# A change to a kernel

A Trainium2 kernel in raw Bass. Each change is traced through the code before it is run; then its result is given, and at the end why.

## The inputs

From the reference program:

~~~python
D_MODEL = 1024
BATCH = 1
SEQ = 512
DEPTH = 1
CHUNK = 64
EPS = 1e-6
NEG = -1e30
SWA_HEADS = 8
SWA_KV_HEADS = 2
SWA_HEAD_DIM = 64
SWA_WINDOW = 128
SWA_WINDOW_CHUNKS = SWA_WINDOW // CHUNK
MLA_HEADS = 8
MLA_Q_RANK = 256
MLA_KV_RANK = 128
MLA_NOPE_DIM = 64
MLA_ROPE_DIM = 32
MLA_V_DIM = 64
MLA_Q_BLOCK = 128
ROPE_THETA = 10000.0
SWA_Q_COLS = SWA_HEADS * SWA_HEAD_DIM
SWA_KV_COLS = SWA_KV_HEADS * SWA_HEAD_DIM
IN_COLS = SWA_Q_COLS + 2 * SWA_KV_COLS + MLA_Q_RANK + MLA_KV_RANK + MLA_ROPE_DIM
D_MIX = SWA_HEADS * SWA_HEAD_DIM + MLA_HEADS * MLA_V_DIM
PEER_HEADS = 8
PEER_N_KEYS = 128
PEER_N_EXPERTS = PEER_N_KEYS * PEER_N_KEYS
PEER_KEY_DIM = 128
PEER_TOPK = 16
PEER_TOKEN_BLOCK = 128
kernel_name = "hybrid_swa_mla_peer_adaln_block"
_drawn_inputs = setup_inputs
def setup_inputs(seed: int = 0) -> dict:
    key = jax.random.key(seed)
    ks = jax.random.split(key, 24)
    f32 = jnp.float32
    L = DEPTH
    def nrm(k, shape, scale):
        return jax.random.normal(k, shape, f32) * scale
    def gain(k, shape):
        return 1.0 + 0.05 * jax.random.normal(k, shape, f32)
    x = jax.random.normal(ks[0], (BATCH, SEQ, D_MODEL), f32)
    c = jax.random.normal(ks[1], (BATCH, D_MODEL), f32)
    positions = (jnp.arange(SEQ, dtype=jnp.int32)[None, :]
                 + jax.random.randint(ks[2], (BATCH, 1), 0, 1024, dtype=jnp.int32))
    return {
        'x': x,
        'c': c,
        'positions': positions,
        'w_ada': nrm(ks[3], (L, D_MODEL, 6 * D_MODEL), 0.5 * D_MODEL ** -0.5),
        'b_ada': nrm(ks[4], (L, 6 * D_MODEL), 0.02),
        'norm1_g': gain(ks[5], (L, D_MODEL)),
        'norm2_g': gain(ks[6], (L, D_MODEL)),
        'w_in': nrm(ks[7], (L, D_MODEL, IN_COLS), D_MODEL ** -0.5),
        'swa_q_norm': gain(ks[8], (L, SWA_HEAD_DIM)),
        'swa_k_norm': gain(ks[9], (L, SWA_HEAD_DIM)),
        'swa_sinks': nrm(ks[10], (L, SWA_HEADS), 1.0),
        'mla_q_a_norm': gain(ks[11], (L, MLA_Q_RANK)),
        'mla_kv_a_norm': gain(ks[12], (L, MLA_KV_RANK)),
        'mla_w_uq': nrm(ks[13], (L, MLA_Q_RANK, MLA_HEADS * (MLA_NOPE_DIM + MLA_ROPE_DIM)), MLA_Q_RANK ** -0.5),
        'mla_w_ukv': nrm(ks[14], (L, MLA_KV_RANK, MLA_HEADS * (MLA_NOPE_DIM + MLA_V_DIM)), MLA_KV_RANK ** -0.5),
        'mla_q_norm': gain(ks[15], (L, MLA_NOPE_DIM + MLA_ROPE_DIM)),
        'mla_k_norm': gain(ks[16], (L, MLA_NOPE_DIM + MLA_ROPE_DIM)),
        'w_out': nrm(ks[17], (L, D_MIX, D_MODEL), D_MIX ** -0.5),
        'peer_w_query': nrm(ks[18], (L, D_MODEL, PEER_HEADS * PEER_KEY_DIM), D_MODEL ** -0.5),
        'peer_sub_keys': nrm(ks[19], (L, PEER_HEADS, 2, PEER_N_KEYS, PEER_KEY_DIM // 2), (PEER_KEY_DIM // 2) ** -0.5),
        'peer_u': nrm(ks[20], (L, PEER_N_EXPERTS, D_MODEL), D_MODEL ** -0.5),
        'peer_v': nrm(ks[21], (L, PEER_N_EXPERTS, D_MODEL), PEER_HEADS ** -0.5),
    }
def setup_inputs(seed=0):
    import zlib
    import numpy as np
    out = dict(_drawn_inputs(seed))
    spreads = {}
    factors = {'norm1_g': 4.591,
     'swa_q_norm': 6.842,
     'swa_k_norm': 7.026,
     'mla_q_a_norm': 8.0,
     'mla_kv_a_norm': 4.289,
     'mla_q_norm': 8.0,
     'mla_k_norm': 8.0,
     'norm2_g': 5.47}
    for name, (base, spread) in spreads.items():
        noise = np.random.default_rng([zlib.crc32(name.encode()), seed]).standard_normal(out[name].shape)
        drawn = base * np.exp(spread * noise) if base else spread * noise
        out[name] = __import__('jax').numpy.asarray(drawn.astype(out[name].dtype))
    for name, factor in factors.items():
        out[name] = (out[name] * factor).astype(out[name].dtype)
    return out
~~~

## The kernel

This version passes the check below. Parts that the changes do not touch are left out, as marked.

~~~python
import concourse.bass as bass
from concourse import mybir
from concourse.alu_op_type import AluOpType as ALU
from contextlib import ExitStack
F32 = mybir.dt.float32
F32R = mybir.dt.float32r
I32 = mybir.dt.int32
U32 = mybir.dt.uint32
ACT = mybir.ActivationFunctionType
X = mybir.AxisListType.X
P = 128
D = 1024
T = 512
KD = D // P
# ... lines 15 to 19 left out
MH, NOPE, ROPE, VD = 8, 64, 32, 64
QK = NOPE + ROPE
# ... lines 22 to 29 left out
PH, NK, KTOP, PD = 8, 128, 16, 64
NT = NK
HB = 4
CH = 512
# ... lines 34 to 37 left out
XR = P // XT
TD = ND * P - XT
SLOTS = PH * KTOP
SU = SLOTS + SLOTS // XR
S0, SEARCH, BUILD, GP, GB = 11, 17, P // (2 * HB), 16, 4
NROWS = 7
# ... lines 44 to 50 left out
def build(nc, xT, c, positions, position_cols, w_ada, b_ada, norm1_g, norm2_g, w_in, swa_q_norm, swa_k_norm,
# ... lines 52 to 54 left out
    with ctx:
        def sem(name):
            return ctx.enter_context(nc.semaphore(name))
        BASE = 16512
        END = 229344
        def region(start, entries):
            out, at = [], start
# ... lines 62 to 69 left out
        (res, ident, ones, iota, cT, b_cols, ada, g1, g2, gs, eps, spent), at0 = region(BASE, [
            ("res", [P, KD, T], F32),
            ("ident", [P, P], F32), ("ones", [P, P], F32), ("iota", [P, P], F32),
            ("cT", [P, KD], F32), ("b_cols", [P, 6 * KD], F32), ("ada", [P, 6 * KD], F32),
            ("g1", [P, KD], F32), ("g2", [P, KD], F32), ("gs", [P, KD], F32), ("eps", [P, 1], F32), ("spent", [P, 3], F32)])
        ring, at1 = region(at0, [(f"ring{i}", [P, KD, CH], F32) for i in range(3)])
        (hT,), at2 = region(at1, [("hT", [P, KD, T], F32)])
        (oT,), _ = region(at1, [("oT", [P, KD, T], F32)])
        (m_late,), _ = region(at0, [("m_late", [P, 2, 2 * MH, QK], F32)])
        (wlo0, whi0, wlo2), _ = region(at0, [("wlo0", [P, KD, CH], F32R), ("whi0", [P, KD, CH], F32R), ("wlo2", [P, KD, CH], F32R)])
        (oTlo,), _ = region(at1, [("oTlo", [P, KD, T], F32R)])
# ... lines 81 to 96 left out
        accs = m2[:].rearrange("p a h d -> p (a h d)")[:, 1024:2048].rearrange("p (a c) -> p a c", a=2)
# ... lines 98 to 111 left out
        (qpT,), _ = region(at1, [("qpT", [P, PH, T], F32)])
        (h2hi, h2lo), at3 = region(at2, [("h2hi", [P, KD, T], F32R), ("h2lo", [P, KD, T], F32R)])
        (y_more,), _ = region(at2, [("y_more", [P, D], F32)])
        (h2T,), at_h = region(at3, [("h2T", [P, KD, T], F32)])
        (skT, rstd2), at_h = region(at_h, [("skT", [P, PH, NK], F32), ("rstd2", [P, T], F32)])
        (whi1,), _ = region(at_h, [("whi1", [P, KD, CH], F32R)])
        (oThi,), _ = region(at2, [("oThi", [P, KD, T], F32R)])
        (sout0, sout1), at_h = region(at_h, [("sout0", [P, 2 * PH, NK], F32), ("sout1", [P, 2 * PH, NK], F32)])
        (sout2,), _ = region(at0, [("sout2", [P, 2 * PH, NK], F32)])
# ... lines 121 to 132 left out
        (wS, E, Ef, E2, wg, aa, cc, spread), at_t = region(at_t, [
            ("wS", [P, P], F32), ("E", [P, SLOTS], U32), ("Ef", [P, SLOTS], F32), ("E2", [P, SU - SLOTS], U32),
            ("wg", [P, SU], F32), ("aa", [P, SU], F32), ("cc", [P, SU], F32), ("spread", [P, XT], F32)])
        at_c = max(at_t, at_a)
        at4 = at_c
        raw, at4 = region(at4, [(f"raw{b}", [P, D], F32) for b in range(3)])
        hi, at4 = region(at4, [(f"hi{b}", [P, D], F32R) for b in range(3)])
        lo, at4 = region(at4, [(f"lo{b}", [P, D], F32R) for b in range(3)])
        act_out, at4 = region(at4, [(f"act_out{b}", [P, TD], F32) for b in range(2)])
        rows, at4 = region(at4, [(f"rows{b}", [P, D], F32) for b in range(3)])
        row_res, _ = region(BASE, [(f"row_res{b}", [P, D], F32) for b in range(4)])
# ... lines 144 to 154 left out
        ps = ctx.enter_context(nc.psum_tensor("ps", [P, 8, 512], F32))
# ... lines 156 to 159 left out
        x1 = nc.dram_tensor("x1", (P, KD, T), F32).ap()
        more = nc.dram_tensor("more", (2, XT, SLOTS), F32).ap()
# ... lines 162 to 166 left out
        chunk_in = [sem(f"chunk_in{i}") for i in range(6)]
# ... lines 168 to 173 left out
        eps_ready = sem("eps_ready")
        sd1 = sem("sd1")
        ada_done = sem("ada_done")
        ada_read = sem("ada_read")
# ... lines 178 to 183 stand in the diff
        z_sb = sem("z_sb")
        z_stat = sem("z_stat")
        z_var = sem("z_var")
        z_sd = sem("z_sd")
# ... lines 188 to 244 left out
        s_in = sem("s_in")
        s_free = sem("s_free")
        eq_ready = sem("eq_ready")
        x_cols = sem("x_cols")
# ... lines 249 to 255 stand in the diff
        spread_ready = sem("spread_ready")
        row_in = [sem(f"row_in{b}") for b in range(NROWS)]
        row_used = sem("row_used")
        aa_gelu = sem("aa_gelu")
        cc_ready = sem("cc_ready")
# ... lines 261 to 266 stand in the diff
        a_out = [sem(f"a_out{b}") for b in range(2)]
        gate_in = [sem(f"gate_in{b}") for b in range(2)]
        act_back = [sem(f"act_back{b}") for b in range(4)]
        c_mul = sem("c_mul")
        c_hi = sem("c_hi")
        c_lo = sem("c_lo")
        y_ps = sem("y_ps")
        y_sb = sem("y_sb")
# ... lines 275 to 278 left out
        weights_of = {"ada": w_ada, "in": w_in, "out": w_out, "query": peer_w_query}
        chunks, slot, place, uses = [], [], {}, [0] * 6
        for kind, j, at in (("ada", 2, 0), ("ada", 3, 1), ("ada", 0, 3), ("ada", 1, 4), ("in", 1, 2), ("in", 2, 0), ("in", 0, 1),
                            ("ada", 4, 3), ("ada", 5, 4), ("ada", 8, 3), ("ada", 9, 4), ("out", 0, 2), ("out", 1, 0),
                            ("ada", 6, 5), ("ada", 7, 5), ("query", 0, 2), ("query", 1, 0), ("ada", 10, 5), ("ada", 11, 5)):
            place[kind, j] = len(chunks)
            chunks.append((kind, weights_of[kind], j, min(CH, weights_of[kind].shape[1] - j * CH)))
            slot.append((at, uses[at]))
            uses[at] += 1
        ada_order = [j for kind, _, j, _ in chunks if kind == "ada"]
        direct = [ada_order[1], ada_order[3]]
        prepared = [j for j in ada_order if j not in direct]
        def acc(j):
            return (accs_late if j in (6, 7, 10, 11) else accs)[:, prepared.index(j) % 2, :]
        def ada_at(col):
# ... lines 294 to 299 stand in the diff
        def chunk(n):
            at = slot[n][0]
            return ring[at][:] if at < 3 else spare[at - 3]
        NSMALL = 11
# ... lines 304 to 326 left out
            return q % 6 if q < 2 * TT else 6
        build_at = {p: S0 + (p - 1) * (SEARCH + BUILD) + SEARCH for p in range(1, TT)}
        search_at = {p: build_at[p] - SEARCH for p in range(1, TT)}
        search_at[0] = 0
# ... lines 331 to 337 stand in the diff
        for p in range(1, TT):
# ... lines 339 to 348 stand in the diff
            return (p - 1) * 2 * BUILD + 2 * i + half
        NGROUPS = 2 * sum(steps_of.values())
        def dense(of, k):
            return of[:, k, 0:TD]
# ... lines 353 to 358 left out
        def _(sp):
            def load_chunk(n):
                at, before = slot[n]
                if before:
                    sp.wait_ge(chunk_used[at], before)
                _, w, j, cols = chunks[n]
                sp.dma_start(chunk(n)[:, :, 0:cols],
                             w[:, j * CH:j * CH + cols].rearrange("(k p) n -> p k n", p=P)).then_inc(chunk_in[at], 16)
            sp.dma_start(cT[:], c).then_inc(c_in, 16)
            sp.dma_start(res[:], xT).then_inc(x_in, 16)
            load_chunk(0)
            load_chunk(1)
            for n in range(2, place["out", 1]):
                load_chunk(n)
            sp.wait_ge(mt_ps, 4 * TT)
            load_chunk(place["out", 1])
            sp.wait_ge(o_sb, NU)
            for n in range(place["ada", 6], place["ada", 10]):
                load_chunk(n)
            sp.wait_ge(mix_ps, KD)
# ... lines 379 to 385 stand in the diff
                sp.dma_start(raw[m % 3][:], src).then_inc(t_in[m % 3], 16)
            load_chunk(place["ada", 10])
            for m in range(2):
                load_tile(m)
            load_chunk(place["ada", 11])
            load_tile(2)
            sp.wait_ge(x1_ready, KD)
            sp.dma_start(x1, res[:]).then_inc(x1_out, 16)
            for p in range(1, TT):
                sp.wait_ge(s_copied, p + 1)
                sp.dma_start(keys[p], sout[p][:].rearrange("p a n -> p (a n)")).then_inc(s_out[p % 2], 16)
            def send_gates(p, part):
                sp.wait_ge(g_sb, p * 2 * BUILD + 2)
                part_ = slice(part * (NT // GP), (part + 1) * (NT // GP))
                sp.dma_start(gates[p - 1, :, part_, :], stage[:, part_, :]).then_inc(g_out, 16)
            def load_weights(n):
                if n >= 4:
                    sp.wait_ge(c_mul, n - 3)
                if n % GB == 0:
                    b = n // GB
                    sp.dma_start(gate[b % 2][:], gates[:, :, n:n + GB, :].rearrange("a p i t -> p a i t")).then_inc(gate_in[b % 2], 16)
                sp.wait_ge(a_out[n % 2], 16 * (n // 2 + 2))
                sp.dma_start(act_in[n % 4][:], gelus[n]).then_inc(act_back[n % 4], 16)
            for m in range(3, NT + 2):
                load_tile(m)
                for p in range(1, TT):
                    if m == (6 if p == 1 else build_at[p - 1] + 3):
                        sp.wait_ge(s_free, p)
                        sp.wait_ge(s_out[p % 2], 16 * ((p + 1) // 2))
                        sp.dma_start(s[:].rearrange("p a n -> p (a n)"), keys[p]).then_inc(s_in, 16)
# ... lines 416 to 418 left out
                if m == build_at[TT - 1] + 6:
                    sp.wait_ge(more_ready, 1)
                    sp.dma_start(more[0], Ef[P - XT:P, :]).then_inc(more_out, 16)
                    sp.dma_start(more[1], IJW[P - XT:P, 2, :, :].rearrange("p h k -> p (h k)")).then_inc(more_out, 16)
                if m == build_at[TT - 1] + 8:
                    sp.wait_ge(more_out, 32)
                    sp.dma_start(E2[:].bitcast(F32), more[0].rearrange("t (r k) -> (t r) k", r=XR)).then_inc(more_in, 16)
                    sp.dma_start(wg[:, SLOTS:SU], more[1].rearrange("t (r k) -> (t r) k", r=XR)).then_inc(more_in, 16)
                if m == tail_at + 4:
                    sp.wait_ge(oh_used, NGROUPS + 2)
                    sp.wait_ge(g_out, 16 * GP * (ND - 1))
                    for n in range(4):
                        load_weights(n)
            for n in range(NT):
                if n + 2 < NT:
# ... lines 434 to 443 stand in the diff
        def _(pool):
            nc.gpsimd.memset(eps[:], EPS).then_inc(eps_ready, 1)
            nc.gpsimd.memset(ones[:], 1.0).then_inc(const, 1)
            nc.gpsimd.iota(iota[:], pattern=[[1, P]], base=0, channel_multiplier=0,
# ... lines 448 to 452 left out
            def sum_squares(out, squares, ready, done, count):
                for k in range(1, count):
# ... lines 455 to 457 left out
                    nc.gpsimd.tensor_tensor(out, squares[:, 0, :] if k == 1 else out, squares[:, k, :], ALU.add).then_inc(done, 1)
# ... lines 459 to 467 left out
            def low_u(m):
                pool.wait_ge(t_hi, m + 1)
                nc.gpsimd.tensor_tensor(lo[m % 3][:], raw[m % 3][:], hi[m % 3][:].bitcast(F32), ALU.subtract).then_inc(u_lo, 1)
            def gather(g):
                if g == 0:
                    pool.wait_ge(e_ready, 1)
                    pool.wait_ge(x_tok_ready, 1)
                    pool.wait_ge(x1_out, 16)
                if g >= NROWS:
                    pool.wait_ge(row_used, g - NROWS + 1)
                if g == SLOTS:
                    pool.wait_ge(more_in, 32)
                table, slot_ = (u_rows, g) if g < SU else (v_rows, g - SU)
                at = E[:, slot_:slot_ + 1] if slot_ < SLOTS else E2[:, slot_ - SLOTS:slot_ - SLOTS + 1]
                nc.gpsimd.indirect_dma_start(rows[g % NROWS], None, table,
# ... lines 483 to 489 stand in the diff
                    g += 1
            while g < 2 * SU:
                gather(g)
                g += 1
        @block.scalar
        def _(act):
            steps = [0]
            def settled(ins):
                steps[0] += 1
                ins.then_inc(act_step, 1)
                act.wait_ge(act_step, steps[0])
            act.sem_inc(gelu_done, 1)
            act.sem_inc(g_sb, 2)
            for b in range(2):
                act.sem_inc(a_out[b], 16)
# ... lines 505 to 518 left out
            for k in range(KD):
                nc.scalar.activation(hT[:, k, :], res[:, k, :], ACT.Square).then_inc(sq1, 1)
            act.wait_ge(const, 1)
            act.wait_ge(ms1, 1)
# ... lines 523 to 529 stand in the diff
                nc.scalar.activation(hT[:, k, :], hT[:, k, :], ACT.Identity, bias=ada[:, k:k + 1]).then_inc(h_ready, 1)
            act.dma_start(wuq[:], mla_w_uq.rearrange("(k p) n -> p k n", p=P)).then_inc(up_in, 16)
            act.dma_start(wukv[:], mla_w_ukv).then_inc(up_in, 16)
            def copy_z(n, tt):
                q = z_order.index(n) * TT + tt
                cols = chunks[place["in", n]][3]
                act.wait_ge(z_ps, q + 1)
                dst, src = z[:, tt, n * CH:n * CH + cols], ps[:, z_bank(q), 0:cols]
# ... lines 538 to 540 left out
                nc.scalar.activation(dst, src, ACT.Copy).then_inc(z_sb, 1)
# ... lines 542 to 562 left out
            for tt in range(TT):
                act.wait_ge(zt_ps, tt + 1)
                nc.scalar.activation(kcT[:, :, tt * P:(tt + 1) * P], ps[:, tt, :].rearrange("p (g t) -> p g t", g=4),
                                     ACT.Copy).then_inc(zt_sb, 1)
            def copy_projections(tt):
# ... lines 568 to 570 left out
                nc.scalar.activation(mq[:, 512:768], ps[:, 1, 0:256], ACT.Copy).then_inc(up_sb, 1)
                act.wait_ge(up_ps, 2 * tt + 2)
                nc.scalar.activation(kvm[:, tt, :], ps[:, 2:4, :].rearrange("p a b -> p (a b)"), ACT.Copy).then_inc(up_sb, 1)
# ... lines 574 to 585 left out
            def copy_queries(tt):
                act.wait_ge(zq_ps, tt + 1)
                nc.scalar.activation(qTs[:, :, tt * P:(tt + 1) * P], ps[:, tt, :].rearrange("p (g t) -> p g t", g=SG),
                                     ACT.Copy).then_inc(zq_sb, 1)
# ... lines 590 to 623 left out
            def exponentials(u):
                kind, b, _, _ = units[u]
# ... lines 626 to 637 left out
            def copy_pt(u):
                kind, b, _, _ = units[u]
# ... lines 640 to 643 left out
                nc.scalar.activation(pt[:, u % 2, slots_, :], ps[:, 4 + u % 2, :].rearrange("p (s q) -> p s q", q=P)[:, slots_, :],
                                     ACT.Copy).then_inc(pt_sb, 1)
            exponentials(0)
            whi, n = parts["out", 0][0], place["out", 0]
            for u in range(NU):
# ... lines 649 to 651 left out
                if u == 16:
                    act.wait_ge(chunk_in[slot[n][0]], 16 * (slot[n][1] + 1))
# ... lines 654 to 660 left out
                if 24 <= u < 24 + KD // 2:
                    nc.scalar.activation(oThi[:, u - 24, :], oT[:, u - 24, :], ACT.Copy).then_inc(o_hi, 1)
            def high_w(key):
                n = place[key]
                act.wait_ge(chunk_in[slot[n][0]], 16 * (slot[n][1] + 1))
                nc.scalar.activation(parts[key][0][:], chunk(n), ACT.Copy).then_inc(w_hi, 1)
            act.wait_ge(o_sb, NU)
            for k in range(KD // 2, KD):
                nc.scalar.activation(oThi[:, k, :], oT[:, k, :], ACT.Copy).then_inc(o_hi, 1)
            high_w(("out", 1))
            nc.scalar.activation(spent[:, 1:2], eps[:], ACT.Sqrt)
            for k in range(KD):
                act.wait_ge(x1_ready, k + 1)
                nc.scalar.activation(h2T[:, k, :], res[:, k, :], ACT.Square).then_inc(sq2, 1)
# ... lines 675 to 685 left out
            for h in range(PH):
                act.wait_ge(qp_ps, h + 1)
                nc.scalar.activation(qpT[:, h, :], ps[:, h % 4, :], ACT.Copy).then_inc(qp_sb, 1)
            def high(m):
# ... lines 690 to 692 left out
                elif m >= NT + 3:
                    act.wait_ge(y_ps, m - NT - 2)
                nc.scalar.activation(hi[m % 3][:], raw[m % 3][:], ACT.Copy).then_inc(t_hi, 1)
# ... lines 696 to 709 left out
            act.sem_inc(gelu_done, 1)
            def gelu(n):
                act.wait_ge(a_ps, n + 1)
                act.wait_ge(a_out[n % 2], 16 * (n // 2 + 1))
                nc.scalar.activation(act_out[n % 2][:], ps[:, DOT_BANKS[n % 2], 0:TD], ACT.Gelu).then_inc(gelu_done, 1)
                act.wait_ge(gelu_done, n + 3)
                act.dma_start(gelus[n], act_out[n % 2][:]).then_inc(a_out[n % 2], 16)
            def weigh_one_hot(p, i, half):
# ... lines 718 to 721 left out
                for t in range(HB):
                    col = (2 * i + half) * HB + t
                    last = nc.scalar.activation(ohW[half][:, t, :], eqI[:, half, t, :], ACT.Copy, scale=wS[:, col:col + 1])
                last.then_inc(ohw_ready, 1)
            def copy_gates(p, i, half):
                q, col = group(p, i, half), (2 * i + half) * HB
                act.wait_ge(oh_used, q + 3)
                nc.scalar.activation(stage[:, :, col:col + HB],
                                     ps[:, 2 + half, :].rearrange("p (t i) -> p i t", t=HB), ACT.Copy).then_inc(g_sb, 1)
# ... lines 731 to 733 left out
            def high_c(n):
                act.wait_ge(c_mul, n + 1)
                if n >= 4:
                    act.wait_ge(y_ps, n - 3)
                nc.scalar.activation(chi[n % 4][:], cf[n % 2][:], ACT.Copy).then_inc(c_hi, 1)
            high(2)
            for n in range(NT):
                if n >= 1:
                    high(n + 2)
                if n in building:
# ... lines 744 to 749 left out
                    if i == 0 and p >= 2:
                        act.wait_ge(g_out, 16 * GP * (p - 1))
                    for half in range(2):
                        copy_gates(p, i, half)
# ... lines 754 to 760 stand in the diff
                for p in range(TT):
                    if n == search_at[p] + (9 if p == 0 else 14):
                        weights(p)
            for n in range(NT):
# ... lines 765 to 769 left out
        def _(pe):
            def arrived(n):
                at, before = slot[n]
                pe.wait_ge(chunk_in[at], 16 * (before + 1))
            def modulation(j):
                order = prepared.index(j)
                pe.wait_ge(acc_done, order + 1)
                for q in range(CH // P):
                    col = j * (CH // P) + q
                    last = nc.tensor.matmul(ada_at(col), acc(j)[:, q * P:(q + 1) * P],
                                            ones[:, 0:1], start=True, stop=True)
                last.then_inc(ada_done, 1)
            def modulation_row(j):
# ... lines 783 to 795 stand in the diff
            pe.sem_inc(oh_used, 2)
            pe.wait_ge(const, 3)
            pe.wait_ge(c_in, 16)
            pe.wait_ge(sq1_sum, KD - 1)
            nc.tensor.matmul(ps[:, 6, :], ones[:], rstd1, start=True, stop=True).then_inc(ms1, 1)
# ... lines 801 to 806 left out
            def z_tile(n, tt):
                at = place["in", n]
                q = z_order.index(n) * TT + tt
                if tt == 0:
                    arrived(at)
# ... lines 812 to 815 left out
                cols = chunks[at][3]
# ... lines 817 to 824 left out
                if tt == TT - 1:
                    pe.wait_ge(z_ps, q + 1)
                    pe.sem_inc(chunk_used[slot[at][0]], 1)
# ... lines 828 to 846 left out
            def project(tt):
                cols = slice(tt * P, (tt + 1) * P)
# ... lines 849 to 898 left out
            def transposes(u):
                kind, b, _, _ = units[u]
# ... lines 901 to 964 left out
            pe.sem_inc(chunk_used[slot[place["out", 0]][0]], 1)
# ... lines 966 to 973 left out
            pe.sem_inc(chunk_used[slot[place["out", 1]][0]], 1)
# ... lines 975 to 977 left out
            nc.tensor.matmul(ps[:, 5, :], ones[:], h2T[:, KD - 1, :], start=False, stop=True).then_inc(ms2, 1)
# ... lines 979 to 982 left out
            pe.sem_inc(chunk_used[slot[place["query", 0]][0]], 1)
# ... lines 984 to 991 left out
            pe.sem_inc(chunk_used[slot[place["query", 1]][0]], 1)
# ... lines 993 to 1009 left out
            def turn_tokens(part, done):
# ... lines 1011 to 1013 left out
                else:
                    pe.wait_ge(row_used, SLOTS)
                for k in range(KD):
                    cols = slice(k * P, (k + 1) * P)
# ... lines 1018 to 1024 stand in the diff
                    cols = slice(k * P, (k + 1) * P)
                    nc.tensor.matmul(out, hi[n % 3][:, cols], dense(h2hi, k), start=(k == 0), stop=False)
                    nc.tensor.matmul(out, hi[n % 3][:, cols], dense(h2lo, k), start=False, stop=False)
                    last = nc.tensor.matmul(out, lo[n % 3][:, cols], dense(h2hi, k), start=False, stop=(k == KD - 1))
# ... lines 1029 to 1057 left out
            def mix(n):
# ... lines 1059 to 1063 left out
                for d in (1, 2, 3, 6, 7, 4, 5, 0) if n == 0 else range(KD):
                    if n == 0 and d == 7:
                        pe.wait_ge(gelu_done, NT + 1)
                    if n == 0 and d == 4:
                        pe.wait_ge(row_used, SU)
                    if n == 0 and d == 0:
                        pe.wait_ge(gelu_done, NT + 2)
                    cols = slice(d * P, (d + 1) * P)
                    out = ps[:, d, 0:TD]
                    nc.tensor.matmul(out, hi[m % 3][:, cols], chi[n % 4][:], start=(n == 0), stop=False)
                    nc.tensor.matmul(out, hi[m % 3][:, cols], clo[n % 4][:], start=False, stop=False)
                    last = nc.tensor.matmul(out, lo[m % 3][:, cols], chi[n % 4][:], start=False, stop=False)
                last.then_inc(y_ps, 1)
            for n in range(NT - 2):
# ... lines 1078 to 1084 stand in the diff
                    m = NT + n
# ... lines 1086 to 1092 stand in the diff
                nc.tensor.matmul(ps[:, d, TD:ND * P], y_more[:, cols], spread[:], start=True, stop=True).then_inc(y_ps, 1)
        @block.vector
        def _(dve):
            steps = [0]
            def settled(ins):
                steps[0] += 1
                ins.then_inc(dve_step, 1)
                dve.wait_ge(dve_step, steps[0])
            tt_ = nc.vector.tensor_tensor
# ... lines 1102 to 1104 left out
            def modulate(j):
                n = place["ada", j]
                order = prepared.index(j)
                at, before = slot[n]
                dve.wait_ge(chunk_in[at], 16 * (before + 1))
                if order >= 2:
                    dve.wait_ge(ada_done, ada_order.index(prepared[order - 2]) + 1)
                sums = acc(j)
                settled(nc.vector.tensor_scalar(sums, chunk(n)[:, 0, :], cT[:, 0:1], None, ALU.mult))
                for k in range(1, KD):
                    settled(nc.vector.scalar_tensor_tensor(out=sums, in0=chunk(n)[:, k, :], scalar=cT[:, k:k + 1],
                                                           in1=sums, op0=ALU.mult, op1=ALU.add))
                dve.sem_inc(chunk_used[at], 1)
                dve.sem_inc(acc_done, 1)
            def modulation(piece, chunks_done):
                dve.wait_ge(ada_done, chunks_done)
                cols = slice(piece * KD, (piece + 1) * KD)
                settled(tt_(ada[:, cols], ps[:, 3, cols] if piece == 0 else ada_ps[:, cols], b_cols[:, cols], ALU.add))
            dve.wait_ge(c_in, 16)
# ... lines 1124 to 1129 stand in the diff
                                                   op0=ALU.add, op1=ALU.mult))
            for k in range(KD):
                nc.vector.scalar_tensor_tensor(out=hT[:, k, :], in0=res[:, k, :], scalar=gs[:, k:k + 1], in1=rstd1,
                                               op0=ALU.mult, op1=ALU.mult).then_inc(h_scaled, 1)
                if k == 5:
                    modulation(0, 4)
                    dve.sem_inc(shift_ready, 1)
# ... lines 1137 to 1139 left out
            tt_(g_mla[0:QK, 0:1], g_mla[0:QK, 0:1], g_mla[0:QK, 1:2], ALU.mult)
            settled(tt_(g_swa[:, 0, :], g_swa[:, 0, :], g_swa[:, SH, :], ALU.mult))
# ... lines 1142 to 1178 left out
            nc.vector.tensor_scalar(rz[:, :, SH:10], ss[:, :, SH:10], 1.0 / SD, EPS, ALU.mult, ALU.add).then_inc(z_var, 1)
# ... lines 1180 to 1190 left out
            def sum_queries(tt):
                dve.wait_ge(zq_stat, tt + 1)
                nc.vector.tensor_reduce(ss[:, tt, 0:SH], zsq_q.rearrange("p (h d) -> p h d", d=SD), X, ALU.add).then_inc(zq_summed, 1)
                dve.wait_ge(zq_summed, tt + 1)
                nc.vector.tensor_scalar(rz[:, tt, 0:SH], ss[:, tt, 0:SH], 1.0 / SD, EPS, ALU.mult, ALU.add).then_inc(z_var, 1)
            dve.wait_ge(trig_ready, 1)
            def rope(tt):
# ... lines 1198 to 1201 left out
                x1, x2 = m[:, :, NOPE:NOPE + 16], m[:, :, NOPE + 16:QK]
# ... lines 1203 to 1210 left out
                tt_(x2, t2, t0, ALU.add).then_inc(m_roped, 1)
            def sum_heads(tt):
                dve.wait_ge(m_sq, tt + 1)
                settled(nc.vector.tensor_reduce(mss[:], msq, X, ALU.add))
                nc.vector.tensor_scalar(mrz[:], mss[:], 1.0 / QK, EPS, ALU.mult, ALU.add).then_inc(m_var, 1)
            def norm_heads(tt):
# ... lines 1217 to 1219 left out
                tt_(m, m, mrz[:].unsqueeze(2).to_broadcast([P, 2 * MH, QK]), ALU.mult).then_inc(m_ready, 1)
            def norm_queries(tt):
# ... lines 1222 to 1224 left out
                tt_(zh, zh, rz[:, tt, 0:SH].unsqueeze(2).to_broadcast([P, SH, SD]), ALU.mult).then_inc(zqn_ready, 1)
# ... lines 1226 to 1263 left out
            def scale_probs(u):
                kind, b, _, _ = units[u]
# ... lines 1266 to 1273 left out
            def copy_out(u):
                kind, b, sub, j0 = units[u]
                dve.wait_ge(o_ps, u + 1)
                cols = slice(b * P, (b + 1) * P)
# ... lines 1278 to 1292 left out
            def low_w(key, count):
                dve.wait_ge(w_hi, count)
                whi, wlo = parts[key]
                tt_(wlo[:], chunk(place[key]), whi[:].bitcast(F32), ALU.subtract).then_inc(w_split, 1)
# ... lines 1297 to 1306 left out
            for m in range(KD):
                dve.wait_ge(mix_ps, m + 1)
                nc.vector.scalar_tensor_tensor(out=res[:, m, :], in0=ps[:, m % 4, :], scalar=ada[:, 2 * KD + m:2 * KD + m + 1],
                                               in1=res[:, m, :], op0=ALU.mult, op1=ALU.add).then_inc(x1_ready, 1)
# ... lines 1311 to 1316 left out
            def low_h2(k):
                dve.wait_ge(h2_hi, k + 1)
                nc.vector.scalar_tensor_tensor(out=h2lo[:, k, :], in0=h2T[:, k, :],
                                               scalar=ada[:, 3 * KD + k:3 * KD + k + 1],
                                               in1=h2hi[:, k, :].bitcast(F32), op0=ALU.add, op1=ALU.subtract).then_inc(h2_split, 1)
# ... lines 1322 to 1331 left out
            dve.sem_inc(ada_read, 1)
# ... lines 1333 to 1353 left out
            def row_dot(g):
                if g == SLOTS:
                    dve.wait_ge(x_tok_ready, 2)
                dve.wait_ge(row_in[g % NROWS], 16 * (g // NROWS + 1))
                row = rows[g % NROWS]
                nc.vector.scalar_tensor_tensor(out=row, in0=row, scalar=1.0, in1=x_tok, op0=ALU.mult, op1=ALU.mult,
                                               accum_out=aa[:, g:g + 1]).then_inc(row_used, 1)
            def search(p, pause):
# ... lines 1362 to 1366 left out
                dve.sem_inc(s_free, 1)
# ... lines 1368 to 1381 left out
                tt_(eW[:], best[:], best[:, :, 0:1].to_broadcast([P, PH, KTOP]), ALU.subtract).then_inc(best_ready, 1)
# ... lines 1383 to 1406 left out
            def one_hot(p, i, half):
                q, col = group(p, i, half), (2 * i + half) * HB
# ... lines 1409 to 1423 left out
            nc.vector.tensor_reduce(spread[:], ident[:].rearrange("p (t r) -> p t r", r=XR), X, ALU.add).then_inc(spread_ready, 1)
# ... lines 1425 to 1448 left out
            def weigh(n):
# ... lines 1450 to 1460 left out
                tt_(c[:, sent:TD], a[:, sent:TD], stage[:, n, 0:TD - sent], ALU.mult).then_inc(c_mul, 1)
            def low_c(n):
                dve.wait_ge(c_hi, n + 1)
                tt_(clo[n % 4][:], cf[n % 2][:], chi[n % 4][:].bitcast(F32), ALU.subtract).then_inc(c_lo, 1)
            def low_v(n):
                m = NT + n
                dve.wait_ge(t_hi, m + 1)
                tt_(lo[m % 3][:], raw[m % 3][:], hi[m % 3][:].bitcast(F32), ALU.subtract).then_inc(v_lo, 1)
            def row_sum(n):
                g = SU + n
                dve.wait_ge(row_in[g % NROWS], 16 * (g // NROWS + 1))
                dve.wait_ge(cc_ready, 1)
                if n == SLOTS:
                    dve.wait_ge(a_ps, NT)
                row, y = rows[g % NROWS], y_tok if n < SLOTS else y_more
                if n in (0, SLOTS):
                    nc.vector.tensor_scalar(y[:], row, cc[:, n:n + 1], None, ALU.mult).then_inc(row_used, 1)
                else:
                    dve.wait_ge(row_used, g)
                    nc.vector.scalar_tensor_tensor(out=y[:], in0=row, scalar=cc[:, n:n + 1], in1=y[:],
                                                   op0=ALU.mult, op1=ALU.add).then_inc(row_used, 1)
            dve.wait_ge(oh_used, NGROUPS + 2)
# ... lines 1483 to 1492 stand in the diff
            weigh(2)
            low_c(1)
            low_v(0)
            low_c(2)
            low_v(1)
            for n in range(NT):
                if n + 3 < NT:
                    weigh(n + 3)
                if n + 2 < NT:
# ... lines 1502 to 1513 stand in the diff
    import numpy as np
    import concourse.bacc as bacc
    from concourse.bass_utils import run_bass_kernel_spmd as run
    a = {n: np.asarray(v) for n, v in inputs.items()}
    def cols(v):
        return np.ascontiguousarray(v.reshape(-1, P).T)
    sent = {
        "xT": np.ascontiguousarray(a["x"][0].T.reshape(KD, P, T).transpose(1, 0, 2)),
        "c": cols(a["c"][0]),
        "positions": np.ascontiguousarray(a["positions"][0]),
        "position_cols": cols(a["positions"][0]),
        "w_ada": a["w_ada"][0], "b_ada": cols(a["b_ada"][0]),
        "norm1_g": cols(a["norm1_g"][0]), "norm2_g": cols(a["norm2_g"][0]),
# ... lines 1527 to 1546 left out
~~~

## The check

Each version is built for the chip and then run in the instruction-level simulator with its race detector on. The run must end, and the outputs must be finite and agree with the reference within bounds. A version can fail by a data race, a semaphore race, a deadlock, NaN or inf, wrong values, a read of memory that it has not written, or a refusal by the build. The simulator fills memory that was never written with NaN and refuses most reads of bytes that still belong to an earlier tile. The race detector takes semaphore waits and drains, with what follows from them, as order. Queue order serves between TensorE's matmuls and transposes, except in the row-tile case below; on another engine it does not order a compute instruction's write after an earlier compute instruction's read, whatever the distance. It also counts as data races, when nothing orders them, two engines on one PSUM bank and 32-partition quadrant, reads included; two matmuls from different row tiles of one tiling mode into one bank and quadrant; and two Pool instructions in which different Q7 cores both read or both write the same 16 partitions, the cores being counted from each operand's start partition. A wait on an engine's compute instruction covers its earlier compute instructions. Most reads of SBUF or PSUM bytes last written under another tensor's name are refused, padding included.

## Change 1, to the kernel above

~~~diff
--- before.py
+++ after.py
@@ -178,6 +178,7 @@
         ada_row = sem("ada_row")
         ada_row_sb = sem("ada_row_sb")
         shift_ready = sem("shift_ready")
+        half_done = sem("half_done")
         h_scaled = sem("h_scaled")
         h_ready = sem("h_ready")
         z_ps = sem("z_ps")
@@ -249,7 +250,7 @@
         x_tok_ready = sem("x_tok_ready")
         e_ready = sem("e_ready")
         x1_out = sem("x1_out")
-        x1_in = sem("x1_in")
+        x1_in = [sem(f"x1_in{b}") for b in range(2)]
         more_ready = sem("more_ready")
         more_out = sem("more_out")
         more_in = sem("more_in")
@@ -261,6 +262,7 @@
         t_in = [sem(f"t_in{b}") for b in range(3)]
         t_hi = sem("t_hi")
         u_lo = sem("u_lo")
+        own_lo = sem("own_lo")
         v_lo = sem("v_lo")
         a_ps = sem("a_ps")
         gelu_done = sem("gelu_done")
@@ -294,6 +296,8 @@
             return ps[:, 3, col:col + 1] if col < KD else ada_ps[:, col:col + 1]
         def row_ps(j):
             return ps[0:1, 4 + direct.index(j), :]
+        def row_cols(j):
+            return CH if j == direct[0] else CH // 2
         def ada_rows(j):
             at = T * (1 + direct.index(j))
             return pb[:].rearrange("p a j k -> p (a j k)")[0:1, at:at + CH]
@@ -331,7 +335,7 @@
         steps_of = {p: BUILD if p < TT - 1 else BUILD - XT // (2 * HB) for p in range(1, TT)}
         tail_at = build_at[TT - 1] + steps_of[TT - 1]
         building = {build_at[p] + i: (p, i) for p in range(1, TT) for i in range(steps_of[p])}
-        FILL, PAUSES, MORE = {1: 12, 2: 10, 3: 10}, 15, 4
+        FILL, PAUSES, EARLY, LAST = {1: 9, 2: 11, 3: 12}, 15, 4, NT - 4
         def products(i):
             return 3 if i % 5 == 3 else 2
         row_step = []
@@ -339,10 +343,17 @@
             row_step += [search_at[p] + 1 + j * PAUSES // FILL[p] for j in range(FILL[p])]
             row_step += [build_at[p] + i for i in range(steps_of[p]) for _ in range(products(i))]
         assert len(row_step) >= SLOTS
-        sums_at = [n for n in range(NT) for _ in range(2 if n % MORE == MORE - 1 else 1)][:SU]
-        more_at = tail_at + 3 + (SU - SLOTS) // 2
-        row_step = row_step[:SLOTS] + [tail_at + 2 + j // 2 for j in range(SU - SLOTS)] + [NT + n for n in sums_at]
+        sums_at = [j * LAST // (SU - EARLY) for j in range(SU - EARLY)]
+        more_at = tail_at + 2 + (SU - SLOTS) // 2
+        row_step = row_step[:SLOTS] + [tail_at + 2 + j // 2 for j in range(SU - SLOTS)] + \
+            [more_at + 1 + j // 2 for j in range(EARLY)] + [NT + n for n in sums_at]
         assert len(row_step) == 2 * SU
+        own_low = [tail_at + 4 + 3 * j for j in range(5)]
+        def low_done(m):
+            mine = sum(o <= m for o in own_low)
+            return (own_lo, mine) if m in own_low else (u_lo, m + 1 - mine)
+        D_LAST = tuple(range(KD // 2, KD)) + tuple(range(KD // 2))
+        assert [(2 * SU - j) % NROWS for j in (7, 6)] == [5, 6]
         x_tok = ps[:, 4:6, :].rearrange("p a c -> p (a c)")
         v_rows = v_tiles.rearrange("n p d -> (n p) d")
         def group(p, i, half):
@@ -379,7 +390,7 @@
             sp.dma_start(skT[:], sub_keys).then_inc(sk_in, 16)
             def load_tile(m):
                 if 3 <= m < NT + 3:
-                    sp.wait_ge(u_lo, m - 2)
+                    sp.wait_ge(*low_done(m - 3))
                 elif m >= NT + 3:
                     sp.wait_ge(v_lo, m - NT - 2)
                 src = u_tiles[m] if m < NT else v_tiles[m - NT]
@@ -434,10 +445,13 @@
                     load_tile(NT + n + 2)
                 if n + 4 < NT:
                     load_weights(n + 4)
+            sp.wait_ge(x1_out, 16)
+            sp.wait_ge(row_used, 2 * SU - 5)
+            sp.dma_start(res[:, KD // 2:KD, :], x1[:, KD // 2:KD, :]).then_inc(x1_in[0], 16)
             sp.wait_ge(row_used, 2 * SU)
-            sp.dma_start(res[:], x1).then_inc(x1_in, 16)
-            for d in range(KD):
-                sp.wait_ge(y_sb, d + 1)
+            sp.dma_start(res[:, 0:KD // 2, :], x1[:, 0:KD // 2, :]).then_inc(x1_in[1], 16)
+            for i, d in enumerate(D_LAST):
+                sp.wait_ge(y_sb, i + 1)
                 sp.dma_start(outT[d], res[:, d, :]).then_inc(out_done, 16)
             sp.wait_ge(out_done, 16 * KD)
         @block.gpsimd
@@ -483,7 +497,8 @@
                                              bass.IndirectOffsetOnAxis(ap=at, axis=0)).then_inc(row_in[g % NROWS], 16)
             g = 0
             for m in range(NT):
-                low_u(m)
+                if m not in own_low:
+                    low_u(m)
                 most = g + (1 if m < build_at[1] else 3)
                 while g < min(2 * SU, most) and (row_step[g - NROWS] <= m - 2 if g >= NROWS else m >= S0 + 3 + g):
                     gather(g)
@@ -523,7 +538,7 @@
             nc.scalar.activation(rstd1, ps[:, 6, :], ACT.Sqrt, bias=eps[:], scale=1.0 / D).then_inc(sd1, 1)
             for j in direct:
                 act.wait_ge(ada_row, direct.index(j) + 1)
-                nc.scalar.activation(ada_rows(j), row_ps(j), ACT.Copy).then_inc(ada_row_sb, 1)
+                nc.scalar.activation(ada_rows(j)[:, 0:row_cols(j)], row_ps(j)[:, 0:row_cols(j)], ACT.Copy).then_inc(ada_row_sb, 1)
             act.wait_ge(shift_ready, 1)
             for k in range(KD):
                 act.wait_ge(h_scaled, k + 1)
@@ -754,7 +769,7 @@
                     continue
                 if n == more_at:
                     act.wait_ge(row_used, SU)
-                    nc.scalar.activation(cc[:], aa[:], ACT.Gelu).then_inc(aa_gelu, 1)
+                    nc.scalar.activation(ps[:, 1, 0:SU], aa[:], ACT.Gelu).then_inc(aa_gelu, 1)
                 if n >= NT - 3:
                     high_c(n - (NT - 3))
                 gelu(n)
@@ -783,13 +798,17 @@
                 n = place["ada", j]
                 arrived(n)
                 for k in range(KD):
-                    last = nc.tensor.matmul(row_ps(j), cT[:, k:k + 1], chunk(n)[:, k, :], start=(k == 0), stop=(k == KD - 1))
+                    last = nc.tensor.matmul(row_ps(j)[:, 0:row_cols(j)], cT[:, k:k + 1], chunk(n)[:, k, 0:row_cols(j)],
+                                            start=(k == 0), stop=(k == KD - 1))
                 last.then_inc(ada_row, 1)
             def modulation_turned(j):
+                if row_cols(j) < CH:
+                    pe.wait_ge(half_done, 1)
+                for q in range(row_cols(j) // P, CH // P):
+                    nc.tensor.matmul(ada_at(j * (CH // P) + q), accs[:, 0, q * P:(q + 1) * P], ones[:, 0:1], start=True, stop=True)
                 pe.wait_ge(ada_row_sb, direct.index(j) + 1)
-                for q in range(CH // P):
-                    col = j * (CH // P) + q
-                    last = nc.tensor.matmul(ada_at(col), ada_rows(j)[:, q * P:(q + 1) * P], ones[0:1, 0:1],
+                for q in range(row_cols(j) // P):
+                    last = nc.tensor.matmul(ada_at(j * (CH // P) + q), ada_rows(j)[:, q * P:(q + 1) * P], ones[0:1, 0:1],
                                             start=True, stop=True)
                 last.then_inc(ada_done, 1)
                 pe.sem_inc(chunk_used[slot[place["ada", j]][0]], 1)
@@ -1018,7 +1037,7 @@
                     last = nc.tensor.transpose(x_tok[:, cols], part[:, cols], ident[:])
                 last.then_inc(x_tok_ready, 1)
             def dot(n):
-                pe.wait_ge(u_lo, n + 1)
+                pe.wait_ge(*low_done(n))
                 pe.wait_ge(gelu_done, n + 1)
                 out = ps[:, DOT_BANKS[n % 2], 0:TD]
                 for k in range(KD):
@@ -1078,7 +1097,7 @@
                 mix(n)
             pe.wait_ge(v_lo, NT)
             pe.wait_ge(c_lo, NT)
-            for d in range(KD):
+            for d in D_LAST:
                 cols = slice(d * P, (d + 1) * P)
                 out = ps[:, d, 0:TD]
                 for n in range(NT - 2, NT):
@@ -1086,7 +1105,7 @@
                     nc.tensor.matmul(out, hi[m % 3][:, cols], chi[n % 4][:], start=False, stop=False)
                     nc.tensor.matmul(out, hi[m % 3][:, cols], clo[n % 4][:], start=False, stop=False)
                     nc.tensor.matmul(out, lo[m % 3][:, cols], chi[n % 4][:], start=False, stop=(n == NT - 1))
-                if d == 0:
+                if d == D_LAST[0]:
                     pe.wait_ge(row_used, 2 * SU)
                     pe.wait_ge(spread_ready, 1)
                 nc.tensor.transpose(ps[:, d, ND * P:T], y_tok[:, cols], ident[:])
@@ -1124,6 +1143,19 @@
             modulate(prepared[0])
             reverse(rstd1, sd1)
             modulate(prepared[1])
+            def modulate_half(j):
+                n = place["ada", j]
+                at, before = slot[n]
+                cols = slice(row_cols(j), CH)
+                dve.wait_ge(chunk_in[at], 16 * (before + 1))
+                dve.wait_ge(ada_done, 1)
+                sums = accs[:, 0, cols]
+                settled(nc.vector.tensor_scalar(sums, chunk(n)[:, 0, cols], cT[:, 0:1], None, ALU.mult))
+                for k in range(1, KD):
+                    settled(nc.vector.scalar_tensor_tensor(out=sums, in0=chunk(n)[:, k, cols], scalar=cT[:, k:k + 1],
+                                                           in1=sums, op0=ALU.mult, op1=ALU.add))
+                dve.sem_inc(half_done, 1)
+            modulate_half(direct[1])
             dve.wait_ge(small_in, 16 * NSMALL)
             modulation(1, 2)
             settled(nc.vector.scalar_tensor_tensor(out=gs[:], in0=ada[:, KD:2 * KD], scalar=1.0, in1=g1[:],
@@ -1483,10 +1515,16 @@
             tt_(y_tok[:].rearrange("p (k t r) -> p k t r", k=KD, r=XR), gathered_more(h2hi).bitcast(F32), gathered_more(h2lo).bitcast(F32), ALU.add)\
                 .then_inc(x_cols, 1)
             for g in range(SLOTS, SU):
+                m = tail_at + 3 + (g - SLOTS) // 2
+                if (g - SLOTS) % 2 == 0 and m in own_low:
+                    dve.wait_ge(t_hi, m + 1)
+                    tt_(lo[m % 3][:], raw[m % 3][:], hi[m % 3][:].bitcast(F32), ALU.subtract).then_inc(own_lo, 1)
                 row_dot(g)
             dve.wait_ge(aa_gelu, 1)
             dve.wait_ge(more_in, 32)
-            tt_(cc[:], cc[:], wg[:], ALU.mult).then_inc(cc_ready, 1)
+            tt_(cc[:], ps[:, 1, 0:SU], wg[:], ALU.mult).then_inc(cc_ready, 1)
+            for n in range(EARLY):
+                row_sum(n)
             weigh(0)
             weigh(1)
             low_c(0)
@@ -1502,12 +1540,13 @@
                     low_v(n + 2)
                 for j, at in enumerate(sums_at):
                     if at == n:
-                        row_sum(j)
+                        row_sum(EARLY + j)
                 if n + 3 < NT:
                     low_c(n + 3)
-            dve.wait_ge(x1_in, 16)
-            for d in range(KD):
-                dve.wait_ge(y_ps, NT - 2 + d + 1)
+            for i, d in enumerate(D_LAST):
+                if i % (KD // 2) == 0:
+                    dve.wait_ge(x1_in[i // (KD // 2)], 16)
+                dve.wait_ge(y_ps, NT - 2 + i + 1)
                 nc.vector.scalar_tensor_tensor(out=res[:, d, :], in0=ps[:, d, :], scalar=ada[:, 5 * KD + d:5 * KD + d + 1],
                                                in1=res[:, d, :], op0=ALU.mult, op1=ALU.add).then_inc(y_sb, 1)
 def kernel(**inputs):
~~~

### Trace

1. Hunks in order.
 - New semaphores `half_done`, `own_lo`. `x1_in` becomes two semaphores.
 - `row_cols(j)`: 512 for `direct[0]`, 256 for `direct[1]`.
 - `FILL`, `EARLY`, `LAST`, `sums_at`, `more_at`, `row_step` reshaped. `MORE` goes. `own_low`, `low_done`, `D_LAST` and an assert are new.
 - SP: `load_tile` waits on `low_done(m - 3)`. The reload of `res` splits in halves and the output order becomes `D_LAST`.
 - Pool: skips `low_u` for `own_low`.
 - ACT: copies fewer row columns. The Gelu of `aa` goes to PSUM bank 1.
 - PE: half-width row product, `modulation_turned` reads `accs[:, 0, ...]` for the rest, `dot` waits on `low_done`, last loop in `D_LAST` order.
 - DVE: `modulate_half`, five low parts, `cc` from bank 1, four early `row_sum`, final loop by halves.

2. Constants. `XT` is in an unprinted line. The assert `[(2 * SU - j) % NROWS for j in (7, 6)] == [5, 6]` selects among divisors: XT=8 gives SU=136 and 265%7=6; XT=16 gives 144 and 281%7=1; XT=32 gives XR=4, SU=160, 313%7=5, 314%7=6. So XT=32 fits, with TD=352 if ND=3. Then `build_at` = 28, 61, 94, `steps_of[3]` = 12, `tail_at` = 106, `more_at` = 124, `own_low` = 110, 113, 116, 119, 122.

3. Length of `row_step`. Fill is 9+11+12=32. Builds give 35+35+26=96. Total 128 = SLOTS, so the first assert holds. Then 32 + 4 + 156 = 192, total 320 = 2*SU. `sums_at` runs 0, 0, 1, 2, ... to 155*124//156 = 123, inside range(NT).

4. Half modulation. `ada_order` is 2,3,0,1,4,..., so `direct` = [3, 1] and `prepared` = [2,0,4,...]. `modulate_half(1)` writes `accs[:, 0, 256:512]`, last used by chunk 2. Does `dve.wait_ge(ada_done, 1)` cover PE's read of it? The wait in `modulate`, `ada_order.index(...) + 1`, counts `ada_done` in `ada_order`, so 1 is chunk 2. PE's call lines are left out, but that count fits.

5. Is the new data in `accs[:, 0]` overwritten early? `modulate(4)` waits only for `ada_done` 1, whereas PE now reads slot 0 at the fourth modulation. DVE executes `modulation(0, 4)` at k == 5, which waits for 4, before any further `modulate` in the printed order. The increment is on the last matmul of the second loop, after the new ones in PE order. That settles the overwrite.

6. Columns. For j=1, q in 2,3 go to `ada_at(6)`, `ada_at(7)` from `accs`, and q in 0,1 to columns 4,5 from the row. ACT copies exactly `[:, 0:256]`, which PE wrote. For j=3 the first loop is empty. The chunk in spare[1] is freed by PE's `chunk_used` after `half_done` and after `ada_row_sb`, so both readers are finished. Each step of the sum is `settled`. Bank 3 is read by DVE only after `ada_done` 4.

7. A cycle here? DVE's half needs PE's chunk-2 modulation, which needs `acc_done` 1, given before. PE's turned(1) needs `half_done`, with nothing on DVE in front of it that needs turned(1): `modulation(1, 2)` comes after and needs two. No cycle.

8. `low_done`. For m=109: `u_lo` 110. m=110: `own_lo` 1. m=111: `u_lo` 112-1=111, and Pool has done 0..109 and 111, which is 111 tiles. m=122: `own_lo` 5. m=127: `u_lo` 123 = 128-5. Right. In DVE's loop, g=128,130,... gives m=109..124, so 110 falls at g=130, 113 at 136, 122 at 154; all five occur.

9. Races on `lo` and `raw`. DVE waits `t_hi >= m + 1`, the same wait Pool's `low_u` uses. The wait in `high` that protects the buffers from `dot(m-3)` is left out; both writers rely on the same chain. `load_tile(m+3)` waits for `own_lo`, so raw is read before reload. `dot` waits for the right writer.

10. Deadlock through DVE. At g=154 DVE waits for `t_hi` 123: ACT's `high(122)` at n=120 follows `gelu(119)`, which needs `dot(119)` and `own_lo` 4, given at g=148. Good. At g=130 it needs row_dot(128), hence `x_tok_ready` 2. PE's second `turn_tokens` call is in a left-out line. Its work is nominally below 110, but the printed text does not fix it.

11. ACT at n=124 waits `row_used` 160 after `high(126)`. Gather 159 needs `row_step[152]` = 120, so m=122; Pool can reach 126. Gather 166 at m=125 waits `row_used` 160, which needs only row_dot 159. Gather 163 needs `row_step[156]` = 122, m=124. Gather 167 waits `row_used` 161 and comes after `low_u(127)`. The early sums therefore have their rows before ACT's `high_c(0)` at n=125 needs `weigh(0)`. No loop closes.

12. New fill in the searches. For p=1, gathers 0..8 go at m=14..22; ACT blocks at the earliest at n=25 with `high(27)` issued. For p=3, gather 101 needs `row_step[94]` = 83, m=85, before 93. Fine.

13. Bank 1. The order in `mix(0)` and its waits put the dots in 7 and 0; tokens hold 4 and 5, gates 2 and 3. ACT's Gelu writes fp32 from SBUF, which the Trainium skill's PSUM page permits. `a_ps` 124 covers earlier PE work and `row_used` 160 earlier DVE work. DVE reads after `aa_gelu`, with one PSUM input. PE next writes bank 1 in `mix(0)`; its waits are left out, yet `clo[0]` comes from `low_c(0)`, after the `cc` product on DVE. A `c_lo` wait covers it.

14. Early `row_sum(0)` overwrites `y_tok`, last read by PE's turn; row_dot(SLOTS) waited `x_tok_ready` 2. It waits for `cc_ready`. `y_more`, over `h2hi`, is still guarded by `a_ps` NT.

15. Reload. `row_res2`, `row_res3` cover bytes 8..16 KiB of `res`, that is k=4..7, and would be rows 5 and 6. Their last uses are g=313 and 314; `row_used` 315 = 2*SU-5 covers both. Rows 3 and 4 are last used by 318 and 317... more exactly 318 is slot 3 and 319 slot 4; the second wait at 320 covers them. The append of `row_res` to `rows` is left out; the assert agrees with it.

16. End loop. PE's first d is 4, where it waits for all row sums before reading `y_tok`. `y_ps` becomes 126+i+1, DVE waits exactly that, halves use `x1_in[0]` at i=0 and `x1_in[1]` at i=4, and SP's `y_sb` count follows i. SP's waits depend on nothing after it.

17. Weighing. No fault follows from the printed lines. The riskiest new access is the Gelu result in bank 1, closed by `aa_gelu` before and the `c_lo` order after; the next is the half reload, closed by `row_used` 315. Residual risk lies in unprinted PE placement. The forecast is a pass.

Verdict before the run: it passes the check (chance of passing: 83 in 100).

### Result

The version passed the check. It also gave the right result on a Trainium2 chip.

## Why change 1 passed

A near version failed with a semaphore race:

~~~text
SemaphoreRace: DVE (I-18815) waits for semaphore $201 x1_in >= 16, which can be met by SP (I-1227) (incremented it to 16) and also by SP (I-1229) (incremented it to 32): on hardware the wait may pass after either.
~~~

From that version to this one:

~~~diff
--- before.py
+++ after.py
@@ -251,5 +251,5 @@
         e_ready = sem("e_ready")
         x1_out = sem("x1_out")
-        x1_in = sem("x1_in")
+        x1_in = [sem(f"x1_in{b}") for b in range(2)]
         more_ready = sem("more_ready")
         more_out = sem("more_out")
@@ -448,7 +448,7 @@
             sp.wait_ge(x1_out, 16)
             sp.wait_ge(row_used, 2 * SU - 5)
-            sp.dma_start(res[:, KD // 2:KD, :], x1[:, KD // 2:KD, :]).then_inc(x1_in, 16)
+            sp.dma_start(res[:, KD // 2:KD, :], x1[:, KD // 2:KD, :]).then_inc(x1_in[0], 16)
             sp.wait_ge(row_used, 2 * SU)
-            sp.dma_start(res[:, 0:KD // 2, :], x1[:, 0:KD // 2, :]).then_inc(x1_in, 16)
+            sp.dma_start(res[:, 0:KD // 2, :], x1[:, 0:KD // 2, :]).then_inc(x1_in[1], 16)
             for i, d in enumerate(D_LAST):
                 sp.wait_ge(y_sb, i + 1)
@@ -1546,5 +1546,5 @@
             for i, d in enumerate(D_LAST):
                 if i % (KD // 2) == 0:
-                    dve.wait_ge(x1_in, 16 * (1 + i // (KD // 2)))
+                    dve.wait_ge(x1_in[i // (KD // 2)], 16)
                 dve.wait_ge(y_ps, NT - 2 + i + 1)
                 nc.vector.scalar_tensor_tensor(out=res[:, d, :], in0=ps[:, d, :], scalar=ada[:, 5 * KD + d:5 * KD + d + 1],
~~~

The place most easily broken is the split reload of `res`. SP sends k=4..7 after `row_used` 2 * SU - 5 and k=0..3 after `row_used` 2 * SU. Nothing makes SP wait for the first DMA before it issues the second, so both can be in flight.

The near version gave both DMAs one `x1_in`. Its message says the DVE wait for 16 can be met by SP (I-1227), which raised it to 16, and by SP (I-1229), which raised it to 32. That rule comes from the message. The DMA skill page gives the chip's side: a DMA's +16 is made of increments by engines that finish independently, so a second DMA in flight can fill the count before the first has landed.

This version declares `x1_in = [sem(f"x1_in{b}") for b in range(2)]`, gives each DMA its own, and DVE waits `x1_in[i // (KD // 2)]` for 16 at i=0 and i=4. Each wait then has a single producer.

The early half is also safe as to data. The assert puts the row buffers of gathers 2 * SU - 7 and 2 * SU - 6 in slots 5 and 6, likely `row_res2` and `row_res3`, which overlie k=4..7. `row_used` 2 * SU - 5 counts both uses. `D_LAST` begins with k=4..7, so DVE takes that half first.

The trace in hindsight. The decisive steps are 15 and 16. Step 15 closes the data side of the reload. Step 16 notes that the halves use `x1_in[0]` and `x1_in[1]`, but never asks whether one semaphore would do, so the risk the near run exposed is only passed over.

False words: step 15, "Rows 3 and 4 are last used by 318 and 317". With SU=160, 317 % 7 is 2; slot 4 is last used by 319, as the same step then states. Step 2 also overstates what the assert settles: XT=4 gives SU=132, and 257 % 7 = 5 and 258 % 7 = 6 meet it too. Among the printed lines, XT=4 is ruled out by the DVE loop over `range(SLOTS, SU)`, which would then have four steps and meet only the first of the five `own_low` tiles, so that `dot` would wait for `own_lo` forever.

Steps 2, 9, 10, 13, 14 and 15 rest partly on left-out lines or inference: `XT`, the wait in `high`, the second `turn_tokens` call, bank use and the waits in `mix`, the place of `y_tok`, and how `row_res` joins `rows`. The pass settles those doubts for this version.

To carry over. When one DMA is split into two that can be in flight together and a consumer waits for the first alone, check that each has its own semaphore, and that each half's wait covers the last use of the bytes it overwrites.
